# Two-layer hybrid trunk of sink attention, gated linear attention, latent attention

A Trainium2 kernel in raw Bass, and a series of changes to it. Each change is traced through the code, then its result is given.

The kernel runs `DEPTH` = 2 layers over a 1024-by-512 activation kept in `xt`, and TensorE, ScalarE and VectorE each walk the same `SCHEDULE` inside their own layer loops. Weights arrive in `PIECES` = 78 pieces per layer, are split into high and low parts on ScalarE and GpSimd, and are multiplied on TensorE a quarter of a piece at a time, with attention, gating and normalisation steps placed between. PSUM is divided into three `ring` banks, four `nat` banks and one `aux` bank, and the SBUF buffers `work`, `y_nat` and `y_pre` are reused by successive phases. `Signal` objects turn a layer and a step count into a semaphore value, and explicit waits on those values order producers and consumers across engines. The sum of squares behind the normalisation of `xt` is collected by `square` on ScalarE and `add_square` on VectorE through the two `sq` buffers and `sq_sum`.

## The inputs

The reference program's inputs, by name, type and shape:

~~~text
x: float32 [1, 512, 1024]
norm_g: float32 [2, 1024]
w_in: float32 [2, 1024, 6832]
a_sinks: float32 [2, 8]
w_oa: float32 [2, 512, 1024]
w_alpha: float32 [2, 16, 256]
b_alpha: float32 [2, 256]
b_head_g: float32 [2, 128]
w_ob: float32 [2, 512, 1024]
cq_g: float32 [2, 256]
w_uq: float32 [2, 256, 768]
ckv_g: float32 [2, 128]
w_ukv: float32 [2, 128, 1024]
w_oc: float32 [2, 512, 1024]
w_out: float32 [2, 1024, 1024]
final_g: float32 [1024]
~~~

## The kernel

This version passes the check below. Parts that the changes do not touch are left out, as marked.

~~~python
from contextlib import ExitStack
import numpy as np
import concourse.bass as bass
from concourse import mybir
F32 = mybir.dt.float32
F32R = mybir.dt.float32r
ALU = mybir.AluOpType
ACT = mybir.ActivationFunctionType
AX_X = mybir.AxisListType.X
DEPTH, D, S, CHUNK, P = 2, 1024, 512, 64, 128
EPS, NEG = 1e-6, -1e30
KT = D // P
TT = S // P
NC = S // CHUNK
A_HEADS, A_KV, A_DH = 8, 2, 64
GROUP = A_HEADS // A_KV
B_HEADS, B_DK, B_DV, B_RANK, B_TAU = 4, 64, 128, 16, 16.0
C_HEADS, C_QR, C_KVR, C_NOPE, C_ROPE, C_V = 8, 256, 128, 64, 32, 64
C_DH = C_NOPE + C_ROPE
A_SCALE, C_SCALE = A_DH ** -0.5, C_DH ** -0.5
BR = 512 // P
PX, PY = 0, 1
PQA = 2
PN1 = 6
PQB = 10
PCQ, PCKV = 12, 14
PN2 = 15
PG = [19, 35, 54]
PM = [23, 39, 58]
PO = [31, 50, 66]
PUKV, PUQ = 47, 48
PW = 70
PIECES = 78
RAW, HL = 3, 3
LATE = 2
WARM = 20
def outputs_of(p):
    if PN1 <= p < PN1 + 4 or PN2 <= p < PN2 + 4:
        return 0
    if any(o <= p < o + 4 for o in PO):
        return 2
    return {PUKV: 8, PUQ: 3, PUQ + 1: 3}.get(p, 1)
def first_output(p):
    return sum(outputs_of(q) for q in range(p))
def signals_before(p):
    return sum(max(outputs_of(q), 1) for q in range(p))
def gate_index(p):
    for b in range(3):
        if PG[b] <= p < PG[b] + 4:
            return b, p - PG[b]
        if PM[b] <= p < PM[b] + 8:
            return b, 4 + p - PM[b]
    return None
def make_schedule():
    todo = [("split_x", 0)]
    def piece(*ps):
        for p in ps:
            for q in range(4):
                todo.append(("quarter", 4 * p + q))
    def half(p, n):
        todo.extend(("quarter", 4 * p + 2 * n + q) for q in range(2))
    def step(*names):
        for name, i in names:
            todo.append((name, i))
    piece(PX)
    step(("rms", 0))
    piece(PY)
# ... lines 68 to 71 left out
    step(("gla_gate", 0))
    piece(PQA + 3)
    step(("gla_gate", 1))
    piece(PN1, PN1 + 1)
    step(("gla_decay", 0))
    piece(PN1 + 2)
    step(("gla_decay", 1))
    piece(PN1 + 3)
    step(("gla_end", 0))
    piece(PQB, PQB + 1, PCQ, PCQ + 1, PCKV, PN2)
    step(("latent", 0))
    piece(PN2 + 1)
    step(("latent_norm", 0), ("latent", 1), ("latent_hi", 0))
    piece(PN2 + 2)
    step(("latent_norm", 1), ("latent_lo", 0), ("latent_hi", 1))
    piece(PN2 + 3)
    g, m = PG[0], PM[0]
    piece(g)
    step(("latent_lo", 1), ("tanh", 0), ("gla_state", 0))
    half(g + 1, 0)
    step(("gla_state", 1))
    half(g + 1, 1)
    step(("tanh", 1), ("silu", 0), ("gla_state", 2))
    half(g + 2, 0)
    step(("gla_state", 3))
    half(g + 2, 1)
    step(("tanh", 2), ("silu", 1))
    piece(g + 3)
    step(("tanh", 3), ("silu", 2))
    for h in range(B_HEADS):
        step(("gla_read", h), ("quarter", 4 * m + h))
    step(("silu", 3))
    for h in range(B_HEADS + 1):
        if h < B_HEADS:
            step(("gla_norm", h))
        quarters_of = [("quarter", 4 * (m + 1 + h) + q) for q in range(4)]
        todo.extend(quarters_of[:3])
# ... lines 109 to 119 left out
    step(("tanh", 11))
    def quarters(n):
        for _ in range(min(n, len(fill))):
            q = fill.pop(0)
            todo.append(("quarter", q))
            g = gate_index(q // 4)
            if q % 4 == 3 and g is not None:
                b, j = g
                todo.append(("tanh", 12 * b + j))
                if 1 <= j <= BR:
                    todo.append(("silu", BR * b + j - 1))
# ... lines 131 to 149 left out
            todo.append(("divide_a", s))
    quarters(len(fill))
    todo.append(("y_lo", TT - 1))
    piece(PUKV, PUQ, PUQ + 1, *range(PO[1], PO[1] + 4))
    fill = [4 * p + q for p in range(PG[2], PG[2] + 12) for q in range(4)]
    nc_ = TT * C_HEADS
    quarters(8)
    for i in range(nc_ + 3):
        if 2 <= i < nc_ + 2:
            todo.append(("turn", na + i - 2))
        if i < nc_:
            todo.append(("score_c", i))
        if i >= 3:
            todo.append(("value_c", i - 3))
        if i not in (12, 14):
            quarters(1)
        y, h = divmod(i - 3 + 1, C_HEADS)
        if y >= 1 and 1 <= h < 4:
            todo.append((("turn_y", "y_hi", "y_lo")[h - 1], TT + y - 1))
    quarters(1)
    todo.append(("turn_y", 2 * TT - 1))
    quarters(1)
    todo.append(("y_hi", 2 * TT - 1))
    quarters(len(fill) - 1)
    todo.append(("y_lo", 2 * TT - 1))
    quarters(1)
    piece(*range(PO[2], PO[2] + 4), *range(PW, PW + KT))
    return todo
SCHEDULE = make_schedule()
AUX = [s for s in SCHEDULE if s[0] in ("rms", "rstd_nat", "gla_gate", "gla_decay", "gla_end", "latent",
                                       "gla_norm", "turn_y")]
G_X, G_BH, G_CQ, G_CKV, SINKS = 0, 8, 9, 11, 12
PARAMS = 20
ONES, IDENT, LATER, MEMBER = 0, 128, 256, 384
CONSTS = 386
class Signal:
    def __init__(self, ctx, nc, name, per_layer, before=0):
        self.sem = ctx.enter_context(nc.semaphore(name))
        self.per_layer, self.before = per_layer, before
    def at(self, layer, n):
        assert n > 0 or self.before > 0, "a wait on a register's value needs it above zero"
        return layer * self.per_layer + (self.before + max(n, 1 - self.before))
def build_hybrid_trunk(nc, x_t, pieces, params, alpha, tables, consts, final_g, out_t, k_rope_dram, q_rope_dram):
    with ExitStack() as ctx:
        def sb(name, shape, dt=F32):
            return ctx.enter_context(nc.sbuf_tensor(name, shape, dt))
        def sig(name, per_layer, before=0):
            return Signal(ctx, nc, name, per_layer, before)
# ... lines 198 to 207 left out
        bank_g = sb("bank_g", [P, 4096])
        bank_a = sb("bank_a", [P, 6144])
        lat_hi = sb("lat_hi", [P, 3, S], F32R)
        lat_lo = sb("lat_lo", [P, 3, S], F32R)
        rope = sb("rope", [P, 4, S])
        rstd = sb("rstd", [P, S])
        work = sb("work", [P, 5, S])
        y_nat = sb("y_nat", [P, S])
        y_pre = sb("y_pre", [P, S])
        con = sb("con", [P, CONSTS])
        par_all = sb("par_all", [P, DEPTH, PARAMS])
        par = sb("par", [P, PARAMS])
        alpha_all = sb("alpha_all", [P, DEPTH, B_HEADS * B_DK])
# ... lines 221 to 228 left out
        sink_in = sb("sink_in", [P, 2, GROUP])
        sink_exp = sb("sink_exp", [P, TT, A_HEADS])
        sums = sb("sums", [P, TT, A_HEADS])
        recip = sb("recip", [P, A_HEADS])
        ones, ident = con[:, ONES:ONES + P], con[:, IDENT:IDENT + P]
        later, member = con[:, LATER:LATER + P], con[:, MEMBER:MEMBER + 2]
        prob, prob_t = [work[:, i, :] for i in range(3)], [work[:, 3 + i, :] for i in range(2)]
        k_dec = bank_g[:, 0:1024].rearrange("p (t n) -> p t n", t=TT)
        v_b = bank_g[:, 1024:3072].rearrange("p (t n) -> p t n", t=TT)
        q_b = bank_g[:, 3072:4096].rearrange("p (t n) -> p t n", t=2)
        k_c = bank_g[:, :].rearrange("p (h n) -> p h n", h=C_HEADS)
        q_a = bank_a[0:64, 0:4096].rearrange("p (h n) -> p h n", h=A_HEADS)
        k_a = bank_a[0:64, 4096:5120].rearrange("p (t n) -> p t n", t=2)
# ... lines 242 to 256 left out
        ring = [ctx.enter_context(nc.psum_tensor(f"ring{i}", [P, S], F32)) for i in range(3)]
        nat = [ctx.enter_context(nc.psum_tensor(f"nat{i}", [P, S], F32)) for i in range(4)]
        aux = ctx.enter_context(nc.psum_tensor("aux", [P, S], F32))
# ... lines 260 to 300 left out
        o_read = sig("o_read", 2 * TT, 1)
        sink_neg = sig("sink_neg", 1)
        merged_set = sig("merged_set", 2 * KT)
        merge_hi, merge_lo = sig("merge_hi", KT), sig("merge_lo", KT)
        gained, scaled_dve, scaled_pool = sig("gained", 0), sig("scaled_dve", 0), sig("scaled_pool", 0)
        out_sent = [sig("out_sent_sp", 0), sig("out_sent_act", 0)]
        DVE_TILES = 6
        def attention_of(step):
            if step < TT * A_KV:
                return "a", step // A_KV, step % A_KV, step // A_KV
            c = step - TT * A_KV
            return "c", c // C_HEADS, c % C_HEADS, TT + c // C_HEADS
        LN_EXP = "natural_log_exp_and_others"
        SETUP = 16 * 4
        block = ctx.enter_context(nc.Block())
        @block.sync
        def _(sp):
            for i in range(RAW):
                if i == 1:
                    sp.wait_ge(x_loaded[0].sem, 16)
                sp.dma_start(raw[:, i, :], pieces[i]).then_inc(raw_loaded[i].sem, 16)
                if i == 1:
                    sp.dma_start(rope[:, :, :], tables).then_inc(setup_loaded.sem, 16)
            with sp.Fori(1, DEPTH * PIECES // RAW) as group:
                for i in range(RAW):
                    sp.wait_ge(lo_split.sem, group * RAW + (i - RAW + 1))
                    sp.dma_start(raw[:, i, :], pieces[group * RAW + i]).then_inc(raw_loaded[i].sem, 16)
            for j in range(DVE_TILES):
                sp.wait_ge(scaled_dve.sem, j + 1)
                sp.dma_start(out_t[:, j, :], gates[:, j, :]).then_inc(out_sent[0].sem, 16)
            sp.wait_ge(out_sent[0].sem, 16 * DVE_TILES)
            sp.wait_ge(out_sent[1].sem, 16 * (KT - DVE_TILES))
        @block.gpsimd
        def _(pool):
            with pool.Fori(0, DEPTH * PIECES // RAW) as group:
                for i in range(RAW):
                    pool.wait_ge(hi_split.sem, group * RAW + (i + 1))
                    nc.gpsimd.tensor_tensor(w_lo[:, i, :], raw[:, i, :], w_hi[:, i, :].bitcast(F32),
                                            ALU.subtract).then_inc(lo_split.sem, 1)
            pool.wait_ge(rstd_set.sem, rstd_set.at(DEPTH, 1))
            for j in range(DVE_TILES, KT):
                pool.wait_ge(gained.sem, j + 1)
                nc.gpsimd.tensor_tensor(gates[:, j, :], gates[:, j, :], rstd[:, :], ALU.mult).then_inc(scaled_pool.sem, 1)
        @block.tensor
        def _(pe):
            def project(layer, quarter):
                p, part = divmod(quarter, 4)
                slot = p % HL
# ... lines 349 to 419 left out
            def aux_bank(layer, u):
                pe.wait_ge(aux_free.sem, aux_free.at(layer, u))
# ... lines 422 to 426 left out
            with pe.Fori(0, DEPTH) as layer:
                u = 0
                for name, i in SCHEDULE:
# ... lines 430 to 496 left out
                    elif name == "score_a":
# ... lines 498 to 500 left out
                        pe.lower_val(value)
                        pe.wait_ge(setup_loaded.sem, SETUP)
                        pe.wait_ge(ready.sem, value)
                        bank = nat[i % 2]
# ... lines 505 to 535 left out
                    elif name in ("value_a", "value_c"):
                        step = i if name == "value_a" else TT * A_KV + i
                        kind, qt, h, q_all = attention_of(step)
                        if kind == "a" and step == 0:
                            pe.wait_ge(v_shifted.sem, v_shifted.at(layer, 32))
                        if h == 0 and q_all > 0:
                            pe.wait_ge(o_read.sem, o_read.at(layer, q_all))
                        pe.wait_ge(turn_out.sem, turn_out.at(layer, step + 1))
                        pt = prob_t[step % 2]
                        if kind == "a":
                            for c in range(2):
                                for r in range(2):
                                    mm = pe.matmul(o_t[r * 64:r * 64 + 64, 2 * h:2 * h + 2, c * 64:c * 64 + 64],
                                                   (v_as, v_a)[c][:, qt, h * A_DH:(h + 1) * A_DH],
                                                   pt[:, :].rearrange("p (a r c n) -> p r c a n", a=2, r=2, c=2)[:, r, c],
                                                   start=True, stop=True)
                        else:
                            for b in range(qt + 1):
                                mm = pe.matmul(o_bank[:, h * C_V:(h + 1) * C_V], pt[:, b * P:(b + 1) * P],
                                               v_c[:, b, h * C_V:(h + 1) * C_V], start=b == 0, stop=b == qt)
                        mm.then_inc(value_done.sem, 1)
                    elif name == "turn_y":
                        aux_bank(layer, u)
                        pe.wait_ge(o_read.sem, o_read.at(layer, i + 1))
                        for f in range(BR):
                            mm = pe.transpose(aux[:, f * P:(f + 1) * P], y_nat[:, f * P:(f + 1) * P], ident)
                    if (name, i) in AUX:
                        mm.then_inc(aux_ready.sem, 1)
                        u += 1
            pe.wait_ge(x_acc.sem, x_acc.at(DEPTH, LATE - 1))
            pe.wait_ge(aux_free.sem, aux_free.at(DEPTH, 0))
            pe.matmul(aux[:, :], ones, sq_sum, start=True, stop=False)
            pe.wait_ge(x_sq.sem, x_sq.at(DEPTH, LATE))
            pe.matmul(aux[:, :], ones, sq[LATE % 2], start=False, stop=True).then_inc(aux_ready.sem, 1)
        @block.scalar
        def _(act):
            def split_hi(layer, p):
                i = p % RAW
                act.wait_ge(raw_loaded[i].sem, raw_loaded[i].at(layer, 16 * (p // RAW + 1)))
                act.wait_ge(proj_done.sem, proj_done.at(layer, signals_before(p - HL + 1) if p >= HL else p - HL + 1))
                nc.scalar.activation(w_hi[:, p % HL, :], raw[:, i, :], ACT.Copy).then_inc(hi_split.sem, 1)
            def rms_of(layer, u, place, dst, n, tmp):
                act.wait_ge(aux_ready.sem, aux_ready.at(layer, u + 1))
                nc.scalar.activation(tmp, aux[:, :], ACT.Ln, scale=1.0 / n, bias=eps[:, 0:1]).then_inc(log_set.sem, 1)
                act.wait_ge(log_set.sem, log_set.at(layer, place + 1))
                nc.scalar.activation(dst, tmp, ACT.Exp, scale=-0.5).then_inc(rough_set.sem, 1)
            def square(layer, n, buffer_used=True):
                if buffer_used:
                    act.wait_ge(x_acc.sem, x_acc.at(layer, n - 2))
                nc.scalar.activation(sq[n % 2], xt[:, (n - 1 - LATE) % KT, :], ACT.Square).then_inc(x_sq.sem, 1)
            act.dma_start(par_all[:, :, :], params).then_inc(par_loaded.sem, 16)
            for j in range(KT // 2):
                act.dma_start(xt[:, 2 * j:2 * j + 2, :], x_t[:, 2 * j:2 * j + 2, :]).then_inc(x_loaded[j].sem, 16)
            act.dma_start(con[:, :], consts).then_inc(setup_loaded.sem, 16)
            act.dma_start(alpha_all[96:96 + B_RANK + 1, :, :], alpha).then_inc(setup_loaded.sem, 16)
            act.dma_start(fin_g[:, :], final_g).then_inc(setup_loaded.sem, 16)
            act.wait_ge(par_loaded.sem, 16)
            for n in range(LATE + 1, KT + 1):
                act.wait_ge(x_loaded[(n - 1 - LATE) // 2].sem, 16)
                square(-1, n, buffer_used=n > LATE + 2)
            with act.Fori(0, DEPTH) as layer:
                u = 0
                for name, i in SCHEDULE:
                    if name == "split_x":
                        nc.scalar.activation(par[:, :], par_all[:, bass.ds(layer, 1), :].rearrange("p a n -> p (a n)"),
                                             ACT.Copy).then_inc(par_set.sem, 1)
                        split_hi(layer, 0)
                        act.wait_ge(par_set.sem, par_set.at(layer, 1))
                        for j in range(KT):
                            act.wait_ge(x_loaded[j // 2].sem, 16)
                            act.wait_ge(proj_free.sem, proj_free.at(layer, j + 1 - KT))
                            if j < 6:
                                act.wait_ge(act_used.sem, act_used.at(layer, j // 2 - 2))
                            elif j == 6:
                                act.wait_ge(proj_done.sem, proj_done.at(layer, 0))
                            nc.scalar.activation(act_hi[:, j, :], xt[:, j, :], ACT.Copy,
                                                 scale=par[:, G_X + j:G_X + j + 1]).then_inc(x_hi.sem, 1)
# ... lines 613 to 616 left out
                        split_hi(layer, 2)
                        act.wait_ge(setup_loaded.sem, SETUP)
                        nc.scalar.activation(w_alpha[96:96 + B_RANK + 1, :],
                                             alpha_all[96:96 + B_RANK + 1, bass.ds(layer, 1), :].rearrange(
                                                 "p a n -> p (a n)"), ACT.Copy).then_inc(par_set.sem, 1)
                    elif name == "quarter" and i % 4 == 3:
# ... lines 623 to 625 left out
                        if p in (PCQ, PCQ + 1, PCKV):
# ... lines 627 to 630 left out
                            elif n == 0:
                                act.wait_ge(x_acc.sem, x_acc.at(layer, LATE))
                            nc.scalar.activation(sq[n % 2], latent[:, n, :], ACT.Square).then_inc(lat_sq.sem, 1)
                        if p >= PO[2] and p < PO[2] + 4:
                            for o in range(2):
# ... lines 636 to 642 left out
                        if p == PUKV:
                            act.wait_ge(k_rope_saved.sem, k_rope_saved.at(layer, 32))
                            act.wait_ge(read_done.sem, read_done.at(layer, B_HEADS))
                            act.dma_start(k_c[C_NOPE:C_DH, :, :],
                                          k_rope_dram.unsqueeze(1).broadcast_to([C_ROPE, C_HEADS, S])
                                          ).then_inc(k_rope_placed.sem, 16)
                        if p == PUQ:
                            act.wait_ge(rope_out.sem, rope_out.at(layer, 24))
                            for half in range(2):
                                act.dma_start(q_rope_dram[half], work[:, 2 * half, :]).then_inc(q_rope_saved.sem, 16)
                            act.wait_ge(q_rope_saved.sem, q_rope_saved.at(layer, 32))
                            for half in range(2):
# ... lines 655 to 683 left out
                    elif name == "gla_decay":
                        act.wait_ge(aux_ready.sem, aux_ready.at(layer, u + 1))
                        nc.scalar.activation(dec[:, 2 * i:2 * i + 2, :].rearrange("p t n -> p (t n)"), aux[:, :],
                                             ACT.Exp).then_inc(aux_free.sem, 1)
                    elif name == "gla_end":
                        act.wait_ge(aux_ready.sem, aux_ready.at(layer, u + 1))
                        nc.scalar.activation(decay[:, :], aux[:, 0:2 * NC], ACT.Exp).then_inc(aux_free.sem, 1)
                    elif name == "latent":
                        if i == 1:
# ... lines 693 to 698 left out
                    elif name == "gla_read":
                        act.wait_ge(read_done.sem, read_done.at(layer, i + 1))
                        if i >= 2:
                            continue
                        nc.scalar.activation(o_sq[i % 2], nat[i][:, :], ACT.Square).then_inc(read_sq.sem, 1)
                    elif name == "gla_norm":
                        if i == 0:
# ... lines 706 to 709 left out
                        if i + 2 < B_HEADS:
                            nc.scalar.activation(o_sq[i % 2], nat[i + 2][:, :], ACT.Square).then_inc(read_sq.sem, 1)
                    elif name == "gla_hi":
                        act.wait_ge(y_pre_set.sem, y_pre_set.at(layer, i + 1))
                        nc.scalar.activation(y_hi[:, i, :], work[:, 2 + i % 2, :], ACT.Copy).then_inc(y_hi_set.sem, 1)
                    elif name in ("score_a", "score_c"):
                        step = i if name == "score_a" else TT * A_KV + i
# ... lines 717 to 731 left out
                                                 bias=neg_top[:, step % 2, 0:1],
                                                 accum_out=sums[:, qt, h:h + 1]).then_inc(exp_done.sem, 1)
                    elif name == "turn":
                        kind, qt, _, _ = attention_of(i)
                        n = (GROUP if kind == "a" else qt + 1) * P
                        act.wait_ge(turn_done.sem, turn_done.at(layer, i + 1))
                        if i >= 2:
                            act.wait_ge(value_done.sem, value_done.at(layer, i - 1))
                        nc.scalar.activation(prob_t[i % 2][:, 0:n], turn_bank[:, 0:n],
                                             ACT.Copy).then_inc(turn_out.sem, 1)
                    elif name == "y_hi":
                        if i < TT:
                            act.wait_ge(o_read.sem, o_read.at(layer, i + 1))
                        else:
                            act.wait_ge(aux_free.sem, aux_free.at(layer, AUX.index(("turn_y", i)) + 1))
                        if i % TT == 0:
                            act.wait_ge(proj_done.sem, proj_done.at(layer, signals_before(PO[i // TT] + 4)))
                        ts = slice((i % TT) * P, (i % TT + 1) * P)
                        nc.scalar.activation(y_hi[:, :, ts], y_pre[:, :].rearrange("p (f n) -> p f n", f=BR),
# ... lines 751 to 754 left out
            for j in range(KT):
                act.wait_ge(proj_free.sem, proj_free.at(DEPTH, j + 1 - KT))
                if j >= KT - LATE:
                    square(DEPTH, j - (KT - LATE) + 1)
# ... lines 759 to 765 left out
        def _(dve):
            def add_square(layer, n):
                dve.wait_ge(x_sq.sem, x_sq.at(layer, n))
                if n == LATE + 1:
                    nc.vector.tensor_copy(sq_sum, sq[n % 2]).then_inc(x_acc.sem, 1)
                else:
                    dve.wait_ge(x_acc.sem, x_acc.at(layer, n - 1))
                    nc.vector.tensor_tensor(sq_sum, sq_sum, sq[n % 2], ALU.add).then_inc(x_acc.sem, 1)
            def refine(layer, u, place, y, n):
                dve.wait_ge(rough_set.sem, rough_set.at(layer, place + 1))
                nc.vector.tensor_tensor(y_nat[:, :], y, y, ALU.mult).then_inc(newton.sem, 1)
                dve.wait_ge(newton.sem, newton.at(layer, 2 * place + 1))
                nc.vector.scalar_tensor_tensor(y_nat[:, :], aux[:, :], n * EPS, y_nat[:, :], ALU.add,
                                               ALU.mult).then_inc(aux_free.sem, 1)
                dve.wait_ge(aux_free.sem, aux_free.at(layer, u + 1))
                nc.vector.tensor_scalar(y_nat[:, :], y_nat[:, :], -0.5 / n, 1.5, ALU.mult,
                                        ALU.add).then_inc(newton.sem, 1)
                dve.wait_ge(newton.sem, newton.at(layer, 2 * place + 2))
                return nc.vector.tensor_tensor(y, y_nat[:, :], y, ALU.mult)
            def rotary_products(layer, before, first, second_half, cos, sin, rows, last_reader=None):
                if before:
                    dve.wait_ge(rope_out.sem, rope_out.at(layer, before))
                ops = [(0, first, cos), (1, second_half, sin), (2, second_half, cos), (3, first, sin)]
                for n, (slot, half, table) in enumerate(ops):
                    last = nc.vector.tensor_tensor(work[rows, slot, :], half, table, ALU.mult)
                    last.then_inc(rope_prod.sem, 1)
            def evacuated(layer, p, n=1):
                dve.wait_ge(proj_done.sem, proj_done.at(layer, signals_before(p) + n))
            def gate_branch(layer, i, bank):
                dve.wait_ge(silu_set.sem, silu_set.at(layer, BR * (2 + i // TT)))
                if i > 0:
                    dve.wait_ge(y_lo_set.sem, y_lo_set.at(layer, BR + i))
                ts = slice((i % TT) * P, (i % TT + 1) * P)
                return nc.vector.tensor_tensor(y_pre[:, :].rearrange("p (f n) -> p f n", f=BR),
                                               bank[:, :].rearrange("p (f n) -> p f n", f=BR),
                                               gates[:, 0:BR, ts], ALU.mult)
            nc.vector.memset(o_rstd, 0.0).then_inc(warm_set.sem, 1)
            nc.vector.memset(eps[:, :], EPS).then_inc(eps_set.sem, 1)
            for free in (proj_free, aux_free, o_read):
                dve.sem_inc(free.sem, free.before)
            for n in range(LATE + 1, KT + 1):
                add_square(-1, n)
            with dve.Fori(0, DEPTH) as layer:
                u = 0
                for name, i in SCHEDULE:
                    if name == "split_x":
                        for j in range(KT):
                            dve.wait_ge(x_hi.sem, x_hi.at(layer, j + 1))
# ... lines 814 to 822 left out
                    elif name == "rms":
                        refine(layer, u, 0, rstd[:, :], D).then_inc(rstd_set.sem, 1)
                        dve.wait_ge(rstd_set.sem, rstd_set.at(layer, 1))
                        dve.wait_ge(setup_loaded.sem, SETUP)
                        nc.vector.tensor_tensor(cos_r, rope[:, 0, :], rstd[:, :], ALU.mult).then_inc(rope_scaled.sem, 1)
                        nc.vector.tensor_tensor(sin_r, rope[:, 1, :], rstd[:, :], ALU.mult).then_inc(rope_scaled.sem, 1)
                    elif name == "rope_k":
                        dve.wait_ge(rope_scaled.sem, rope_scaled.at(layer, 2))
# ... lines 831 to 853 left out
                    elif name == "rstd_nat":
                        dve.wait_ge(aux_ready.sem, aux_ready.at(layer, u + 1))
                        nc.vector.tensor_copy(rstd_nat[:, :], aux[:, :].rearrange("p (t n) -> p t n", t=TT)[:, :, 0]
                                              ).then_inc(aux_free.sem, 1)
                    elif name == "gla_gate":
                        dve.wait_ge(gla_soft.sem, gla_soft.at(layer, 3 * i + 3))
# ... lines 860 to 960 left out
                    elif name in ("value_a", "value_c"):
                        step = i if name == "value_a" else TT * A_KV + i
                        kind, qt, h, q_all = attention_of(step)
                        if kind == "a" and h == A_KV - 1:
                            dve.wait_ge(value_done.sem, value_done.at(layer, step + 1))
                            gate_branch(layer, qt, o_bank).then_inc(o_read.sem, 1)
                        elif kind == "c" and h == C_HEADS - 1:
                            dve.wait_ge(value_done.sem, value_done.at(layer, step + 1))
                            nc.vector.reciprocal(recip[:, :], sums[:, qt, :]).then_inc(denom_set.sem, 1)
                            dve.wait_ge(denom_set.sem, denom_set.at(layer, 2 * TT * A_KV + qt + 1))
                            if qt > 0:
                                v = AUX.index(("turn_y", q_all - 1))
                                dve.wait_ge(aux_ready.sem, aux_ready.at(layer, v + 1))
                            nc.vector.tensor_tensor(y_nat[:, :].rearrange("p (h n) -> p h n", h=C_HEADS),
                                                    o_bank[:, :].rearrange("p (h n) -> p h n", h=C_HEADS),
                                                    recip[:, :].unsqueeze(2).broadcast_to([P, C_HEADS, C_V]),
                                                    ALU.mult).then_inc(o_read.sem, 1)
                    elif name == "quarter" and i % 4 == 3:
# ... lines 979 to 988 left out
                        elif p in (PQA + 1, PQA + 3):
# ... lines 990 to 994 left out
                            dve.wait_ge(rope_out.sem, rope_out.at(layer, 6 + 8 * n))
                            nc.vector.tensor_tensor(work[:, 0, :], ra, cos_r, ALU.mult).then_inc(rope_prod.sem, 1)
                            nc.vector.tensor_tensor(work[:, 3, :], ra, sin_r, ALU.mult).then_inc(proj_free.sem, 1)
                            nc.vector.tensor_tensor(work[:, 1, :], rb, sin_r, ALU.mult).then_inc(rope_prod.sem, 1)
                            nc.vector.tensor_tensor(work[:, 2, :], rb, cos_r, ALU.mult).then_inc(proj_free.sem, 1)
                            dve.wait_ge(proj_free.sem, proj_free.at(layer, first_output(p) + 1))
                            for hh in range(4):
                                h = 4 * n + hh
                                rows = slice(32 * hh, 32 * hh + 32)
                                nc.vector.tensor_tensor(q_a[0:32, h, :], work[rows, 0, :],
                                                        work[rows, 1, :], ALU.subtract).then_inc(rope_out.sem, 1)
                                nc.vector.tensor_tensor(q_a[32:64, h, :], work[rows, 2, :],
                                                        work[rows, 3, :], ALU.add).then_inc(rope_out.sem, 1)
                        elif p == PN1 + 3:
                            evacuated(layer, p)
                            dve.wait_ge(aux_free.sem, aux_free.at(layer, AUX.index(("gla_decay", 1)) + 1))
                            for t in range(TT):
                                nc.vector.scalar_tensor_tensor(k_dec[:, t, :], nat[t][:, 0:256], rstd_nat[:, t:t + 1],
                                                               dec[:, t, :], ALU.mult, ALU.mult)
                                nc.vector.tensor_scalar(v_a[:, t, :], nat[t][:, 256:384], rstd_nat[:, t:t + 1], None,
                                                        ALU.mult).then_inc(nat_free.sem, 1)
                        elif p == PN2 + 3:
# ... lines 1017 to 1024 left out
                        elif PCQ <= p <= PCKV:
# ... lines 1026 to 1028 left out
                            if p == PCQ + 1:
                                dve.wait_ge(lat_sq.sem, lat_sq.at(layer, 2))
                                nc.vector.tensor_tensor(sq_sum, sq[0], sq[1], ALU.add).then_inc(lat_acc.sem, 1)
                        elif p in range(PO[0], PO[0] + 4) or p in range(PO[1], PO[1] + 4) or p in range(PO[2], PO[2] + 4):
                            b = [o <= p < o + 4 for o in PO].index(True)
# ... lines 1034 to 1052 left out
                        elif p == PUKV:
                            dve.wait_ge(read_done.sem, read_done.at(layer, B_HEADS))
                            dve.wait_ge(value_done.sem, value_done.at(layer, TT * A_KV))
                            for o in range(8):
                                evacuated(layer, p, o + 1)
# ... lines 1058 to 1064 left out
                        elif p in (PUQ, PUQ + 1):
                            if p == PUQ:
# ... lines 1067 to 1069 left out
                                cos, sin = rope[:, 2, :], rope[:, 3, :]
                                nc.vector.tensor_tensor(work[:, 0, :], ra, cos, ALU.mult).then_inc(rope_prod.sem, 1)
                                nc.vector.tensor_tensor(work[:, 3, :], ra, sin, ALU.mult).then_inc(proj_free.sem, 1)
                                nc.vector.tensor_tensor(work[:, 1, :], rb, sin, ALU.mult).then_inc(rope_prod.sem, 1)
                                nc.vector.tensor_tensor(work[:, 2, :], rb, cos, ALU.mult).then_inc(proj_free.sem, 1)
                                dve.wait_ge(proj_free.sem, proj_free.at(layer, f + 2))
                                nc.vector.tensor_tensor(work[:, 0, :], work[:, 0, :], work[:, 1, :],
# ... lines 1077 to 1087 left out
                            nc.vector.tensor_tensor(xt[:, p - PW, :], xt[:, p - PW, :], res,
                                                    ALU.add).then_inc(proj_free.sem, 1)
                            if PW < p <= PW + KT - LATE:
                                add_square(layer, LATE + p - PW)
                    if (name, i) in AUX:
                        u += 1
            for n in range(1, LATE):
                add_square(DEPTH, n)
            refine(DEPTH, 0, 0, rstd[:, :], D).then_inc(rstd_set.sem, 1)
            dve.wait_ge(rstd_set.sem, rstd_set.at(DEPTH, 1))
            for j in range(DVE_TILES):
                dve.wait_ge(gained.sem, j + 1)
                nc.vector.tensor_tensor(gates[:, j, :], gates[:, j, :], rstd[:, :], ALU.mult).then_inc(scaled_dve.sem, 1)
# ... lines 1101 to 1104 left out
    def put(layer, p, w, cols, tiles=None):
        w = w[:, cols].reshape(-1, P, len(cols))
        w = w if tiles is None else w[tiles]
        out[layer, p, :, :w.shape[0] * w.shape[2]] = w.transpose(1, 0, 2).reshape(P, -1)
# ... lines 1109 to 1149 left out
def rotary_tables():
    out = np.zeros((P, 4, S), np.float32)
    pos = np.arange(S, dtype=np.float32)
    for n, dim in enumerate((A_DH, C_ROPE)):
        inv = (10000.0 ** (-np.arange(0, dim, 2) / dim)).astype(np.float32)
        ang = (inv[:, None] * pos[None, :]).astype(np.float32)
        reps = P // len(inv)
        out[:, 2 * n] = np.tile(np.cos(ang), (reps, 1))
        out[:, 2 * n + 1] = np.tile(np.sin(ang), (reps, 1))
    return out
def constant_table():
    t = np.arange(P)
    same = t[:, None] // CHUNK == t[None, :] // CHUNK
    out = np.zeros((P, CONSTS), np.float32)
    out[:, ONES:ONES + P] = 1.0
    out[:, IDENT:IDENT + P] = np.eye(P)
    out[:, LATER:LATER + P] = (same & (t[:, None] > t[None, :])) / B_TAU
    out[:, MEMBER:MEMBER + 2] = (t[:, None] // CHUNK == np.arange(2)[None, :]) / B_TAU
    return out
def kernel(x, norm_g, w_in, a_sinks, w_oa, w_alpha, b_alpha, b_head_g, w_ob, cq_g, w_uq, ckv_g, w_ukv, w_oc, w_out,
# ... lines 1170 to 1192 left out
    aps = [nc.dram_tensor(name, a.shape, mybir.dt.from_np(a.dtype), kind="ExternalInput").ap()
           for name, a in arrays.items()]
    out_t = nc.dram_tensor("out_t", (P, KT, S), F32, kind="ExternalOutput").ap()
    k_rope_dram = nc.dram_tensor("k_rope_dram", (C_ROPE, S), F32, kind="Internal").ap()
    q_rope_dram = nc.dram_tensor("q_rope_dram", (2, P, S), F32, kind="Internal").ap()
# ... lines 1198 to 1202 left out
~~~

## The check

Each version is built for the chip and then run in the instruction-level simulator with its race detector on. The run must end, and the outputs must be finite and agree with the reference within bounds. A version can fail by a data race (a PSUM bank conflict among them), a semaphore race, a deadlock, NaN or inf, wrong values, a read of memory that it has not written, or a refusal by the build. The simulator fills memory that was never written with NaN and refuses most reads of bytes that still belong to an earlier tile.

## Change 1, to the kernel above

~~~diff
--- before.py
+++ after.py
@@ -33,7 +33,7 @@
 PIECES = 78
 RAW, HL = 3, 3
 LATE = 2
-WARM = 20
+WARM = 17
 def outputs_of(p):
     if PN1 <= p < PN1 + 4 or PN2 <= p < PN2 + 4:
         return 0
@@ -153,7 +153,7 @@
     piece(PUKV, PUQ, PUQ + 1, *range(PO[1], PO[1] + 4))
     fill = [4 * p + q for p in range(PG[2], PG[2] + 12) for q in range(4)]
     nc_ = TT * C_HEADS
-    quarters(8)
+    quarters(10)
     for i in range(nc_ + 3):
         if 2 <= i < nc_ + 2:
             todo.append(("turn", na + i - 2))
@@ -170,9 +170,8 @@
     todo.append(("turn_y", 2 * TT - 1))
     quarters(1)
     todo.append(("y_hi", 2 * TT - 1))
-    quarters(len(fill) - 1)
+    quarters(len(fill))
     todo.append(("y_lo", 2 * TT - 1))
-    quarters(1)
     piece(*range(PO[2], PO[2] + 4), *range(PW, PW + KT))
     return todo
 SCHEDULE = make_schedule()
@@ -562,11 +561,9 @@
                     if (name, i) in AUX:
                         mm.then_inc(aux_ready.sem, 1)
                         u += 1
-            pe.wait_ge(x_acc.sem, x_acc.at(DEPTH, LATE - 1))
+            pe.wait_ge(x_acc.sem, x_acc.at(DEPTH, LATE))
             pe.wait_ge(aux_free.sem, aux_free.at(DEPTH, 0))
-            pe.matmul(aux[:, :], ones, sq_sum, start=True, stop=False)
-            pe.wait_ge(x_sq.sem, x_sq.at(DEPTH, LATE))
-            pe.matmul(aux[:, :], ones, sq[LATE % 2], start=False, stop=True).then_inc(aux_ready.sem, 1)
+            pe.matmul(aux[:, :], ones, sq_sum, start=True, stop=True).then_inc(aux_ready.sem, 1)
         @block.scalar
         def _(act):
             def split_hi(layer, p):
@@ -1091,7 +1088,7 @@
                                 add_square(layer, LATE + p - PW)
                     if (name, i) in AUX:
                         u += 1
-            for n in range(1, LATE):
+            for n in range(1, LATE + 1):
                 add_square(DEPTH, n)
             refine(DEPTH, 0, 0, rstd[:, :], D).then_inc(rstd_set.sem, 1)
             dve.wait_ge(rstd_set.sem, rstd_set.at(DEPTH, 1))
~~~

The change folds the last residual square into `sq_sum` on VectorE, leaving one final `ones` matmul into `aux`, lowers `WARM`, and shifts late gate quarters earlier in `SCHEDULE`. Two things are to be checked: whether `x_acc.at(DEPTH, LATE)` is reached only once `sq_sum` holds every tile's square, and whether each engine's waits can be met with all remaining `fill` quarters ahead of `("y_lo", 2 * TT - 1)`.

`add_square` starts `sq_sum` with a copy at n = 3 and waits for `x_acc.at(layer, n - 1)` before each later add. In the last layer the `PW` pieces run n = 3 to 8, which are tiles 0 to 5. ScalarE squares tiles 6 and 7 as n = 1 and 2 of `DEPTH`, and `range(1, LATE + 1)` adds both. The add for n = 2 itself waits for `x_acc.at(DEPTH, 1)`, so only that add raises the next value, `x_acc.at(DEPTH, LATE)`. All eight squares are then in `sq_sum`, and the single matmul still raises `aux_ready` once.

`fill` has 48 quarters: 10 go first, 33 in the 35 trips, two around `("turn_y", 7)`, and three before the last `y_lo`. Pieces keep their order and quarters are not `AUX` steps, so counts from `signals_before` and `AUX.index` stand. `gate_branch` needs 12 `silu` steps for the third branch; the twelfth follows quarter 235, now in trip 9 instead of 11, still before `("turn_y", 4)`. Piece 65 already had quarters ahead of that `y_lo`, so its fourth can be met there too.

Verdict: it passes the check.

Result: the version passed the check.

## Change 2, to the kernel above

~~~diff
--- before.py
+++ after.py
@@ -170,9 +170,8 @@
     todo.append(("turn_y", 2 * TT - 1))
     quarters(1)
     todo.append(("y_hi", 2 * TT - 1))
-    quarters(len(fill) - 1)
+    quarters(len(fill))
     todo.append(("y_lo", 2 * TT - 1))
-    quarters(1)
     piece(*range(PO[2], PO[2] + 4), *range(PW, PW + KT))
     return todo
 SCHEDULE = make_schedule()
@@ -304,6 +303,7 @@
         merge_hi, merge_lo = sig("merge_hi", KT), sig("merge_lo", KT)
         gained, scaled_dve, scaled_pool = sig("gained", 0), sig("scaled_dve", 0), sig("scaled_pool", 0)
         out_sent = [sig("out_sent_sp", 0), sig("out_sent_act", 0)]
+        ACT_TILES = 4
         DVE_TILES = 6
         def attention_of(step):
             if step < TT * A_KV:
@@ -590,7 +590,7 @@
             act.dma_start(alpha_all[96:96 + B_RANK + 1, :, :], alpha).then_inc(setup_loaded.sem, 16)
             act.dma_start(fin_g[:, :], final_g).then_inc(setup_loaded.sem, 16)
             act.wait_ge(par_loaded.sem, 16)
-            for n in range(LATE + 1, KT + 1):
+            for n in range(LATE + 1, LATE + 1 + ACT_TILES):
                 act.wait_ge(x_loaded[(n - 1 - LATE) // 2].sem, 16)
                 square(-1, n, buffer_used=n > LATE + 2)
             with act.Fori(0, DEPTH) as layer:
@@ -804,6 +804,11 @@
             for free in (proj_free, aux_free, o_read):
                 dve.sem_inc(free.sem, free.before)
             for n in range(LATE + 1, KT + 1):
+                tile = n - 1 - LATE
+                if tile >= ACT_TILES:
+                    dve.wait_ge(x_loaded[tile // 2].sem, 16)
+                    dve.wait_ge(x_acc.sem, x_acc.at(-1, n - 2))
+                    nc.vector.tensor_tensor(sq[n % 2], xt[:, tile, :], xt[:, tile, :], ALU.mult).then_inc(x_sq.sem, 1)
                 add_square(-1, n)
             with dve.Fori(0, DEPTH) as layer:
                 u = 0
~~~

The change hands the opening squares from tile `ACT_TILES` onward to VectorE and places the last `fill` quarter ahead of the final `y_lo` step. Two things are to be checked: whether every engine's waits can be met in the new order around `("y_lo", 2 * TT - 1)`, and whether each `x_sq` value `add_square` waits for implies that the square it reads from `sq[n % 2]` is complete, whichever engine raised it.

Of the 48 quarters, 43 are issued up to `("y_hi", 7)`, and 259 to 262 already stood ahead of `("y_lo", 7)`. The moved entries are quarter 263, the fourth of piece 65, and `("tanh", 35)`. Neither is an `AUX` step and the pieces keep their order, so counts from `signals_before` and `AUX.index` do not move. The new order holds.

The six opening squares, n = 3 to 8, take `x_sq` to six. ScalarE now makes n = 3 to 6, and VectorE makes 7 and 8. By `(n - 1 - LATE) % KT`, ScalarE's next square is tile 6 as n = 1 of layer 0, into `sq[1]`. `square` holds it only for `x_acc.at(layer, n - 2)`, which is the add of n = 7.

VectorE issues that add, then square 8, then waits for six. Once add 7 is done, ScalarE can lift `x_sq` from five to six while square 8 is in flight. The Trainium skill's page "VectorE: DVE Perf Modes" says a VectorE result is not safe for the next VectorE op without a semaphore, so `sq[0]` can be read stale.

Verdict: it fails with a semaphore race.

Result: the version failed with a semaphore race.

~~~text
SemaphoreRace: Activation (I-3511) increments semaphore 117:x_sq from 6 to 7 and is not ordered after DVE (I-4792)'s wait for it >= 6, which can be met by DVE (I-4790) (incremented it to 6) and also by this update: on hardware the wait may pass after either.
~~~

## Change 3, on top of change 1

~~~diff
--- before.py
+++ after.py
@@ -303,6 +303,7 @@
         merge_hi, merge_lo = sig("merge_hi", KT), sig("merge_lo", KT)
         gained, scaled_dve, scaled_pool = sig("gained", 0), sig("scaled_dve", 0), sig("scaled_pool", 0)
         out_sent = [sig("out_sent_sp", 0), sig("out_sent_act", 0)]
+        ACT_TILES = 4
         DVE_TILES = 6
         def attention_of(step):
             if step < TT * A_KV:
@@ -587,7 +588,7 @@
             act.dma_start(alpha_all[96:96 + B_RANK + 1, :, :], alpha).then_inc(setup_loaded.sem, 16)
             act.dma_start(fin_g[:, :], final_g).then_inc(setup_loaded.sem, 16)
             act.wait_ge(par_loaded.sem, 16)
-            for n in range(LATE + 1, KT + 1):
+            for n in range(LATE + 1, LATE + 1 + ACT_TILES):
                 act.wait_ge(x_loaded[(n - 1 - LATE) // 2].sem, 16)
                 square(-1, n, buffer_used=n > LATE + 2)
             with act.Fori(0, DEPTH) as layer:
@@ -801,6 +802,11 @@
             for free in (proj_free, aux_free, o_read):
                 dve.sem_inc(free.sem, free.before)
             for n in range(LATE + 1, KT + 1):
+                tile = n - 1 - LATE
+                if tile >= ACT_TILES:
+                    dve.wait_ge(x_loaded[tile // 2].sem, 16)
+                    dve.wait_ge(x_acc.sem, x_acc.at(-1, n - 2))
+                    nc.vector.tensor_tensor(sq[n % 2], xt[:, tile, :], xt[:, tile, :], ALU.mult).then_inc(x_sq.sem, 1)
                 add_square(-1, n)
             with dve.Fori(0, DEPTH) as layer:
                 u = 0
~~~

The change leaves the first `ACT_TILES` opening squares on ScalarE and has VectorE compute the later ones into `sq`, both engines incrementing `x_sq`. Two things are to be checked: whether reaching `x_sq.at(-1, n)` always means that square `n` itself has been written, and whether the wait on `x_acc.at(-1, n - 2)` keeps VectorE from overwriting `sq[n % 2]` before its earlier contents are added.

With `ACT_TILES = 4`, ScalarE's opening loop covers n = 3 to 6 and VectorE squares n = 7 and 8 itself. Before square 7, `add_square(-1, 6)` has waited for the fourth increment, so square 7 makes the fifth. ScalarE leaves its loop after n = 6, and its next square is tile 6, numbered n = 1 of layer 0. That call waits for `x_acc.at(layer, n - 2)`, the add of n = 7, because both use `sq[1]`.

VectorE's order is add 7, square 8, then `dve.wait_ge(x_sq.sem, x_sq.at(layer, n))` asking for six. Add 7 releases ScalarE, whose square may finish before square 8. The count is then four plus one plus one, which is six, with square 8 not counted. Six therefore has two possible sources, and the wait does not prove that square 8 is in `sq[0]`.

Overwriting is guarded: square 7 waits for add 5 before it writes `sq[1]`, and square 8 waits for add 6 before it writes `sq[0]`. Only VectorE's chained adds raise `x_acc`, so those values mean what they say. The shared count on `x_sq` alone breaks the version.

Verdict: it fails with a semaphore race.

Result: the version failed with a semaphore race.

~~~text
SemaphoreRace: Activation (I-3506) increments semaphore 117:x_sq from 6 to 7 and is not ordered after DVE (I-4787)'s wait for it >= 6, which can be met by DVE (I-4785) (incremented it to 6) and also by this update: on hardware the wait may pass after either.
~~~

## Change 4, on top of change 1

This one passes the check and is taken as given; later changes start from it.

~~~diff
--- before.py
+++ after.py
@@ -57,8 +57,6 @@
         for p in ps:
             for q in range(4):
                 todo.append(("quarter", 4 * p + q))
-    def half(p, n):
-        todo.extend(("quarter", 4 * p + 2 * n + q) for q in range(2))
     def step(*names):
         for name, i in names:
             todo.append((name, i))
@@ -75,10 +73,8 @@
     piece(PN1, PN1 + 1)
     step(("gla_decay", 0))
     piece(PN1 + 2)
-    step(("gla_decay", 1))
-    piece(PN1 + 3)
-    step(("gla_end", 0))
-    piece(PQB, PQB + 1, PCQ, PCQ + 1, PCKV, PN2)
+    step(("gla_decay", 1), ("gla_end", 0))
+    piece(PN1 + 3, PQB, PQB + 1, PCQ, PCQ + 1, PCKV, PN2)
     step(("latent", 0))
     piece(PN2 + 1)
     step(("latent_norm", 0), ("latent", 1), ("latent_hi", 0))
@@ -87,19 +83,14 @@
     piece(PN2 + 3)
     g, m = PG[0], PM[0]
     piece(g)
-    step(("latent_lo", 1), ("tanh", 0), ("gla_state", 0))
-    half(g + 1, 0)
-    step(("gla_state", 1))
-    half(g + 1, 1)
-    step(("tanh", 1), ("silu", 0), ("gla_state", 2))
-    half(g + 2, 0)
-    step(("gla_state", 3))
-    half(g + 2, 1)
+    step(("latent_lo", 1), ("tanh", 0), ("gla_state", 0), ("gla_state", 1))
+    piece(g + 1)
+    step(("tanh", 1), ("silu", 0), ("gla_state", 2), ("gla_state", 3))
+    piece(g + 2)
     step(("tanh", 2), ("silu", 1))
     piece(g + 3)
-    step(("tanh", 3), ("silu", 2))
-    for h in range(B_HEADS):
-        step(("gla_read", h), ("quarter", 4 * m + h))
+    step(("tanh", 3), ("silu", 2), ("gla_read", 0), ("gla_read", 1), ("gla_read", 2), ("gla_read", 3))
+    piece(m)
     step(("silu", 3))
     for h in range(B_HEADS + 1):
         if h < B_HEADS:
@@ -155,19 +146,17 @@
     nc_ = TT * C_HEADS
     quarters(10)
     for i in range(nc_ + 3):
+        if i >= 3:
+            todo.append(("value_c", i - 3))
         if 2 <= i < nc_ + 2:
             todo.append(("turn", na + i - 2))
         if i < nc_:
             todo.append(("score_c", i))
-        if i >= 3:
-            todo.append(("value_c", i - 3))
         if i not in (12, 14):
             quarters(1)
         y, h = divmod(i - 3 + 1, C_HEADS)
-        if y >= 1 and 1 <= h < 4:
-            todo.append((("turn_y", "y_hi", "y_lo")[h - 1], TT + y - 1))
-    quarters(1)
-    todo.append(("turn_y", 2 * TT - 1))
+        if y >= 1 and h < 3:
+            todo.append((("turn_y", "y_hi", "y_lo")[h], TT + y - 1))
     quarters(1)
     todo.append(("y_hi", 2 * TT - 1))
     quarters(len(fill))
@@ -210,7 +199,7 @@
         lat_lo = sb("lat_lo", [P, 3, S], F32R)
         rope = sb("rope", [P, 4, S])
         rstd = sb("rstd", [P, S])
-        work = sb("work", [P, 5, S])
+        work = sb("work", [P, 4, S])
         y_nat = sb("y_nat", [P, S])
         y_pre = sb("y_pre", [P, S])
         con = sb("con", [P, CONSTS])
@@ -231,7 +220,7 @@
         recip = sb("recip", [P, A_HEADS])
         ones, ident = con[:, ONES:ONES + P], con[:, IDENT:IDENT + P]
         later, member = con[:, LATER:LATER + P], con[:, MEMBER:MEMBER + 2]
-        prob, prob_t = [work[:, i, :] for i in range(3)], [work[:, 3 + i, :] for i in range(2)]
+        prob, prob_t = [work[:, i, :] for i in range(3)], work[:, 3, :]
         k_dec = bank_g[:, 0:1024].rearrange("p (t n) -> p t n", t=TT)
         v_b = bank_g[:, 1024:3072].rearrange("p (t n) -> p t n", t=TT)
         q_b = bank_g[:, 3072:4096].rearrange("p (t n) -> p t n", t=2)
@@ -540,7 +529,7 @@
                         if h == 0 and q_all > 0:
                             pe.wait_ge(o_read.sem, o_read.at(layer, q_all))
                         pe.wait_ge(turn_out.sem, turn_out.at(layer, step + 1))
-                        pt = prob_t[step % 2]
+                        pt = prob_t
                         if kind == "a":
                             for c in range(2):
                                 for r in range(2):
@@ -732,9 +721,9 @@
                         kind, qt, _, _ = attention_of(i)
                         n = (GROUP if kind == "a" else qt + 1) * P
                         act.wait_ge(turn_done.sem, turn_done.at(layer, i + 1))
-                        if i >= 2:
-                            act.wait_ge(value_done.sem, value_done.at(layer, i - 1))
-                        nc.scalar.activation(prob_t[i % 2][:, 0:n], turn_bank[:, 0:n],
+                        if i >= 1:
+                            act.wait_ge(value_done.sem, value_done.at(layer, i))
+                        nc.scalar.activation(prob_t[:, 0:n], turn_bank[:, 0:n],
                                              ACT.Copy).then_inc(turn_out.sem, 1)
                     elif name == "y_hi":
                         if i < TT:
@@ -1004,7 +993,6 @@
                                                         work[rows, 3, :], ALU.add).then_inc(rope_out.sem, 1)
                         elif p == PN1 + 3:
                             evacuated(layer, p)
-                            dve.wait_ge(aux_free.sem, aux_free.at(layer, AUX.index(("gla_decay", 1)) + 1))
                             for t in range(TT):
                                 nc.vector.scalar_tensor_tensor(k_dec[:, t, :], nat[t][:, 0:256], rstd_nat[:, t:t + 1],
                                                                dec[:, t, :], ALU.mult, ALU.mult)
~~~

## Change 5, on top of change 4

~~~diff
--- before.py
+++ after.py
@@ -558,7 +558,7 @@
             def split_hi(layer, p):
                 i = p % RAW
                 act.wait_ge(raw_loaded[i].sem, raw_loaded[i].at(layer, 16 * (p // RAW + 1)))
-                act.wait_ge(proj_done.sem, proj_done.at(layer, signals_before(p - HL + 1) if p >= HL else p - HL + 1))
+                act.wait_ge(proj_done.sem, proj_done.at(layer, signals_before(p - HL + 1) if p >= HL else 0))
                 nc.scalar.activation(w_hi[:, p % HL, :], raw[:, i, :], ACT.Copy).then_inc(hi_split.sem, 1)
             def rms_of(layer, u, place, dst, n, tmp):
                 act.wait_ge(aux_ready.sem, aux_ready.at(layer, u + 1))
@@ -568,24 +568,26 @@
             def square(layer, n, buffer_used=True):
                 if buffer_used:
                     act.wait_ge(x_acc.sem, x_acc.at(layer, n - 2))
-                nc.scalar.activation(sq[n % 2], xt[:, (n - 1 - LATE) % KT, :], ACT.Square).then_inc(x_sq.sem, 1)
+                nc.scalar.activation(sq[n % 2], xt[:, (n - 2) % KT, :], ACT.Square).then_inc(x_sq.sem, 1)
             act.dma_start(par_all[:, :, :], params).then_inc(par_loaded.sem, 16)
             for j in range(KT // 2):
                 act.dma_start(xt[:, 2 * j:2 * j + 2, :], x_t[:, 2 * j:2 * j + 2, :]).then_inc(x_loaded[j].sem, 16)
             act.dma_start(con[:, :], consts).then_inc(setup_loaded.sem, 16)
             act.dma_start(alpha_all[96:96 + B_RANK + 1, :, :], alpha).then_inc(setup_loaded.sem, 16)
+            act.dma_start(rope[:, :, :], tables).then_inc(setup_loaded.sem, 16)
             act.dma_start(fin_g[:, :], final_g).then_inc(setup_loaded.sem, 16)
             act.wait_ge(par_loaded.sem, 16)
-            for n in range(LATE + 1, KT + 1):
-                act.wait_ge(x_loaded[(n - 1 - LATE) // 2].sem, 16)
-                square(-1, n, buffer_used=n > LATE + 2)
+            for n in range(2, KT + 1):
+                if n % 2 == 0:
+                    act.wait_ge(x_loaded[(n - 2) // 2].sem, 16)
+                square(-1, n, buffer_used=n > 3)
             with act.Fori(0, DEPTH) as layer:
                 u = 0
                 for name, i in SCHEDULE:
                     if name == "split_x":
+                        split_hi(layer, 0)
                         nc.scalar.activation(par[:, :], par_all[:, bass.ds(layer, 1), :].rearrange("p a n -> p (a n)"),
                                              ACT.Copy).then_inc(par_set.sem, 1)
-                        split_hi(layer, 0)
                         act.wait_ge(par_set.sem, par_set.at(layer, 1))
                         for j in range(KT):
                             act.wait_ge(x_loaded[j // 2].sem, 16)
~~~

The change renumbers ScalarE's opening squares and the tile `square` reads, adds a `rope` load on ScalarE's queue, and alters `split_hi`'s early `proj_done` wait and its place in `split_x`. Two things are to be checked: whether `setup_loaded` reaching `SETUP` means all setup transfers, every write of `rope` included, have landed, and whether `square` and `add_square` agree on tile, `sq` buffer and `x_sq` count for each `n`.

`SETUP = 16 * 4` is 64. SP's `rope` load and ScalarE's loads of `con`, `alpha_all` and `fin_g` used to supply exactly that. ScalarE's own `rope` load makes five transfers and 80 increments, so 64 can be reached before all of them have landed, and `rope` has two writers. That is a fault, but VectorE's wait for `SETUP` in `rms` and ScalarE's in `split_x` lie inside the layer loops, after the opening squares and adds of those engines.

VectorE's opening loop still starts at n = `LATE + 1` = 3, and `add_square(-1, 3)` waits for the first increment of `x_sq`. ScalarE's loop now starts at n = 2. That square writes `sq[0]` and makes the first increment; n = 3 writes `sq[1]` and makes the second.

VectorE is thus released by square 2, and `nc.vector.tensor_copy(sq_sum, sq[n % 2])` reads `sq[1]`. Square 3 has 512 columns still to stream on ScalarE, and no wait holds the copy for it. `sq[1]` has never been written at that point, so the first opening add reads unwritten memory.

Verdict: it reads memory that it has not written, or goes out of bounds.

Result: the version read memory that it had not written, or went out of bounds.

~~~text
RuntimeError: Attempt to read data for sbuf tensor merged (id: 13) accessed memory that's uninitialized
~~~
